# A change to a kernel

A Trainium2 kernel in Tile. Each change is traced through the code before it is run; then its result is given, and at the end why.

## The inputs

From the reference program:

~~~python
D_MODEL = 1024
BATCH = 1
SEQ = 256
DEPTH = 1
N_HEADS = 8
HEAD_DIM = 64
ATTN_WIDTH = N_HEADS * HEAD_DIM
MOBA_BLOCK = 256
MOBA_TOPK = 3
Q_CHUNK = 64
ROPE_THETA = 500000.0
ROT_DIM = HEAD_DIM // 4
CONV_GROUPS = 8
CONV_WIDTH = 512
CONV_K = 3
D_FF = 2816
FFN_CONV_K = 3
GATE_WIDTH = 2 * D_MODEL
IN_WIDTH = 3 * ATTN_WIDTH + 3 * CONV_WIDTH + GATE_WIDTH
DEEPNORM_ALPHA = (2.0 * DEPTH) ** 0.25
DEEPNORM_BETA = (8.0 * DEPTH) ** -0.25
LN_EPS = 1e-5
kernel_name = "hybrid_moba_shortconv_convffn_deepnorm"
_drawn_inputs = setup_inputs
def setup_inputs(seed: int = 0) -> dict:
    key = jax.random.key(seed)
    ks = jax.random.split(key, 16)
    f32 = jnp.float32
    nrm = lambda k, shape, s: jax.random.normal(k, shape, f32) * s
    return {
        "x": jax.random.normal(ks[0], (BATCH, SEQ, D_MODEL), f32),
        "positions": jnp.broadcast_to(jnp.arange(SEQ, dtype=jnp.int32), (BATCH, SEQ)),
        "w_in": nrm(ks[1], (DEPTH, D_MODEL, IN_WIDTH), D_MODEL ** -0.5),
        "b_gate": nrm(ks[2], (DEPTH, GATE_WIDTH), 0.1),
        "w_attn_out": nrm(ks[3], (DEPTH, ATTN_WIDTH, D_MODEL), ATTN_WIDTH ** -0.5),
        "conv_w_mix": nrm(ks[4], (DEPTH, CONV_K, CONV_WIDTH), CONV_K ** -0.5),
        "w_conv_out": nrm(ks[5], (DEPTH, CONV_WIDTH, D_MODEL), CONV_WIDTH ** -0.5),
        "w_o": nrm(ks[6], (DEPTH, D_MODEL, D_MODEL), DEEPNORM_BETA * D_MODEL ** -0.5),
        "ln1_g": 1.0 + nrm(ks[7], (DEPTH, D_MODEL), 0.02),
        "ln1_b": nrm(ks[8], (DEPTH, D_MODEL), 0.02),
        "w_up": nrm(ks[9], (DEPTH, D_MODEL, 2 * D_FF), D_MODEL ** -0.5),
        "conv_w_ffn": nrm(ks[10], (DEPTH, FFN_CONV_K, 2 * D_FF), FFN_CONV_K ** -0.5),
        "w_down": nrm(ks[11], (DEPTH, D_FF, D_MODEL), DEEPNORM_BETA * D_FF ** -0.5),
        "ln2_g": 1.0 + nrm(ks[12], (DEPTH, D_MODEL), 0.02),
        "ln2_b": nrm(ks[13], (DEPTH, D_MODEL), 0.02),
    }
def setup_inputs(seed=0):
    import zlib
    import numpy as np
    out = dict(_drawn_inputs(seed))
    spreads = {}
    factors = {'b_gate': 5.188, 'ln1_g': 2.749, 'ln1_b': 2.867, 'ln2_g': 2.891, 'ln2_b': 2.747}
    for name, (base, spread) in spreads.items():
        noise = np.random.default_rng([zlib.crc32(name.encode()), seed]).standard_normal(out[name].shape)
        drawn = base * np.exp(spread * noise) if base else spread * noise
        out[name] = __import__('jax').numpy.asarray(drawn.astype(out[name].dtype))
    for name, factor in factors.items():
        out[name] = (out[name] * factor).astype(out[name].dtype)
    return out
~~~

## The kernel

This version passes the check below. Parts that the changes do not touch are left out, as marked.

~~~python
import math
from contextlib import ExitStack
import concourse.bass as bass
import concourse.tile as tile
from concourse import mybir
from concourse._compat import with_exitstack
F32 = mybir.dt.float32
F32R = mybir.dt.float32r
BF16 = mybir.dt.bfloat16
I32 = mybir.dt.int32
U16 = mybir.dt.uint16
AF = mybir.ActivationFunctionType
ALU = mybir.AluOpType
P = 128
S = 256
D = 1024
KT = D // P
H = 8
HD = 64
AW = 512
CW = 512
DFF = 2816
NP = DFF // P
ALPHA = 2.0 ** 0.25
EPS = 1e-5
SCALE = 1.0 / math.sqrt(HD)
NEG = -1e30
INV_FREQ = [1.0, 0.1939227432012558, 0.03760603070259094, 0.007292664609849453,
            0.0014142135623842478, 0.00027424818836152554, 5.318295734468848e-05,
            1.0313385246263351e-05]
TWO_PI = 6.283185307179586
PI_LO = 3.1415925
MAGIC = 12582912.0
def two_pi_parts(n, bits):
    parts, rest = [], TWO_PI
    for _ in range(n):
        e = math.floor(math.log2(rest))
        q = 2.0 ** (e - bits + 1)
        c = math.floor(rest / q) * q
        parts.append(c)
        rest -= c
    parts.append(rest)
    return parts
CHUNK = 2048
PIECES = {0: (0, 512, 1280, 1792), 1: (0, 768, 1792)}
OFF_B, OFF_C, OFF_H, OFF_G = 3 * AW, 3 * AW + CW, 3 * AW + 2 * CW, 3 * AW + 3 * CW
TAIL = 8
LAST = 4
DOWN = {c: (2 * c - 8, 2 * c - 7) for c in range(4, 11)}
def plan():
    chunks, units, first = [], [], {}
    def chunk(*us):
        c, off = len(chunks), 0
        chunks.append([])
        for k, n, blocks in us:
            chunks[c].append(len(units))
            units.append((c, off, k, n, blocks))
            off += k * n
        assert off <= CHUNK
    def mark(name):
        first[name] = len(units)
    def cols(w, c0):
        chunk(*[(8, P, [(w, 0, 8, c0 + u * P, c0 + (u + 1) * P)]) for u in range(2)])
    def rows(w, k):
        chunk(*[(1, D, [(w, k + u, k + u + 1, 0, D)]) for u in range(2)])
    mark("qkv")
    for k in range(KT):
        chunk((1, S, [("xT", k, k + 1, 0, S)]),
              (2, 512, [("w_in", k, k + 1, 0, 1024)]),
              (1, 512, [("w_in", k, k + 1, 1024, 1536)]))
    for off in (OFF_H, OFF_C, OFF_B):
        mark(off)
        for half in range(2):
            chunk(*[(2, 512, [("w_in", k, k + 1, off, off + 512) for k in (4 * half + 2 * u, 4 * half + 2 * u + 1)])
                    for u in range(2)])
    for pr in range(8):
        mark(("g", pr))
        cols("w_in", OFF_G + pr * 256)
    for half in range(2):
        for nm in ("ao", "co"):
            mark((nm, half))
            chunk(*[(4, 256, [(nm, 0, 4, half * 512 + u * 256, half * 512 + u * 256 + 256)]) for u in range(2)])
    mark("wo")
    for k in range(0, 8, 2):
        rows("w_o", k)
    for c in range(NP // 2):
        mark(("up", c))
        for half in range(2):
            chunk(*[(2, 512, [("w_up", k, k + 1, a + (2 * c + i) * P, a + (2 * c + i + 1) * P)
                              for k in (4 * half + 2 * u, 4 * half + 2 * u + 1)
                              for i in range(2) for a in (0, DFF)]) for u in range(2)])
        for d in DOWN.get(c, ())[::2]:
            mark(("dn", d // 2))
            rows("w_dn", d)
    for d in range((NP - TAIL) // 2, NP // 2):
        if ("dn", d) not in first:
            mark(("dn", d))
            rows("w_dn", 2 * d)
    return chunks, units, first
def transfers(chunks, units):
    out, at = [], 0
    for c, us in enumerate(chunks):
        end = units[us[-1]][1] + units[us[-1]][2] * units[us[-1]][3]
        cuts = PIECES.get(c, (0, end))
        assert cuts[-1] == end
        out.append([])
        for a, b in zip(cuts, cuts[1:]):
            out[c].append((a, b, at))
            at += P * (b - a)
    return out
@with_exitstack
def layer_kernel(ctx: ExitStack, tc: tile.TileContext, x, wpack, cpack, ln1_g, ln1_b, ln2_g, ln2_b, out):
    nc = tc.nc
    cst = ctx.enter_context(tc.tile_pool(name="cst", bufs=1))
    big = ctx.enter_context(tc.tile_pool(name="big", bufs=1))
    wp = ctx.enter_context(tc.tile_pool(name="wp", bufs=1))
    tmp = ctx.enter_context(tc.tile_pool(name="tmp", bufs=1))
    psum = ctx.enter_context(tc.tile_pool(name="psum", bufs=4, space=bass.MemoryType.PSUM))
    single = ExitStack()
    ps_pool = single.enter_context(tc.tile_pool(name="qk", bufs=2, space=bass.MemoryType.PSUM))
    ctx.enter_context(tc.manual_schedule())
    def acc_bank(name):
        return psum.tile([P, 512], F32, tag="acc", name=name)
    def ps_bank(name):
        return ps_pool.tile([P, 512], F32, tag="ps", name=name)
    def scratch(shape, name, bufs=None, tag="scr"):
        return tmp.tile(shape, F32, tag=tag, name=name, bufs=bufs or 6)
    halves = None
    xr = None
    RAW_BUFS, HL_BUFS = 3, 9
    RAW_HOMES = {3: "d8", 4: "e8", 5: "rows", 6: "x"}
    EARLY = RAW_BUFS + len(RAW_HOMES)
    chunks, plan_units, U = plan()
    blocks = transfers(chunks, plan_units)
    units = [dict(chunk=c, off=off, shape=(k, n), h=None, l=None) for c, off, k, n, _ in plan_units]
    raws = []
    XR_CHUNK = 26
    def issue_dma(c):
        nonlocal xr
        while len(raws) <= c and len(raws) < len(chunks):
            i = len(raws)
            if i in RAW_HOMES:
                t = big.tile([P, CHUNK], F32, tag=RAW_HOMES[i], name=f"raw{i}")
            else:
                t = wp.tile([P, CHUNK], F32, tag="raw", name=f"raw{i}", bufs=RAW_BUFS)
            raws.append(t)
            for a, b, off in blocks[i]:
                nc.sync.dma_start(t[:, a:b], wpack[off:off + P * (b - a)].rearrange("(p n) -> p n", p=P))
            if i == XR_CHUNK:
                xr = big.tile([P, 2, D], F32, tag="x", name="xr")
                nc.sync.dma_start(xr, x[0].rearrange("(t p) d -> p t d", p=P))
    LAST_UNITS = [U[("dn", i // 2)] + i % 2 for i in range(NP - LAST, NP)]
    rowsum = cst.tile([P, LAST], F32, name="rowsum")
    unread = []
    def alloc(u, part, tag):
        k, n = units[u]["shape"]
        units[u][part] = wp.tile([P, k, n], F32R, tag=tag, name=f"{tag}{u}", bufs=HL_BUFS)
    def split_start(u):
        issue_dma(units[u]["chunk"] + RAW_BUFS - 1)
        alloc(u, "h", "wh")
        alloc(u, "l", "wl")
        return units[u]["h"], units[u]["l"]
    def split_h(u):
        issue_dma(units[u]["chunk"] + RAW_BUFS - 1)
        alloc(u, "h", "wh")
        nc.scalar.activation(units[u]["h"], raw_of(u), AF.Copy)
        if u in LAST_UNITS:
            j = LAST_UNITS.index(u)
            if j == 0:
                unread.append(scratch([P, 512], "unread"))
            nc.scalar.activation(unread[0], raw_of(u)[:, 0, 512:D], AF.Copy, accum_out=rowsum[:, j:j + 1])
    def split_l(u):
        alloc(u, "l", "wl")
        nc.vector.tensor_tensor(units[u]["l"], raw_of(u), units[u]["h"].bitcast(F32), op=ALU.subtract)
    def raw_of(u):
        un = units[u]
        k, n = un["shape"]
        return raws[un["chunk"]][:, un["off"]:un["off"] + k * n].rearrange("p (k n) -> p k n", k=k)
    def split_part(u, k0, k1, eng=None):
        un = units[u]
        hl_split(un["h"][:, k0:k1], un["l"][:, k0:k1], raw_of(u)[:, k0:k1], eng)
    def split(u, eng=None):
        if u < len(units) and units[u]["h"] is None:
            split_start(u)
            split_part(u, 0, units[u]["shape"][0], eng)
        elif u < len(units) and units[u]["l"] is None:
            split_l(u)
    def low(l, src, h):
        nc.vector.tensor_tensor(l, src, h.bitcast(F32), op=ALU.subtract)
    def hl_split(h, l, src, eng=None):
        nc.scalar.activation(h, src, AF.Copy)
        (eng or nc.vector).tensor_tensor(l, src, h.bitcast(F32), op=ALU.subtract)
    ident = cst.tile([P, P], F32, name="ident")
    nc.gpsimd.memset(ident, 0.0)
    nc.gpsimd.affine_select(out=ident, in_=ident, compare_op=ALU.not_equal, fill=1.0, base=0,
                            pattern=[[-1, P]], channel_multiplier=1)
    issue_dma(1)
    warm = acc_bank("warm")
    def warm_up(n):
        some = nc.const_aps.tensor(1.0, (P, P), BF16)
        for i in range(n):
            nc.tensor.matmul(warm[:, 0:P], some, some, start=True, stop=True)
    warm_up(31)
    mask = cst.tile([P, 384], F32, name="mask")
    for c in range(3):
        nc.gpsimd.memset(mask[:, c * P:(c + 1) * P], 0.0)
    nc.gpsimd.affine_select(out=mask[:, 256:384], in_=mask[:, 256:384], compare_op=ALU.is_ge, fill=NEG, base=0,
                            pattern=[[-1, P]], channel_multiplier=1)
    nc.gpsimd.affine_select(out=mask[:, 0:128], in_=mask[:, 0:128], compare_op=ALU.is_ge, fill=NEG, base=0,
                            pattern=[[-1, P]], channel_multiplier=1)
    MASK = [mask[:, 0:128], mask[:, 128:384]]
    PCOL = [slice(0, 128), slice(128, 384)]
    neghalf = cst.tile([P, 1], F32, name="neghalf")
    nc.gpsimd.memset(neghalf, -0.5)
    neghalf2 = cst.tile([P, 1], F32, name="neghalf2")
    ones32 = cst.tile([P, 2], F32, name="ones32")
    nc.gpsimd.memset(ones32, 1.0)
    ones = cst.tile([P, 2], F32R, name="ones")
    invf = cst.tile([P, 8], F32, name="invf")
    for i, f in enumerate(INV_FREQ):
        nc.gpsimd.memset(invf[:, i:i + 1], f)
    consts = cst.tile([P, 162], F32, name="consts")
    nc.sync.dma_start(consts, cpack)
    posi = consts[:, 160:162].bitcast(I32)
    xT = big.tile([P, KT, 2, S], F32R, tag="xT", name="xT")
    xh, xl = xT[:, :, 0], xT[:, :, 1]
    def w_ffn(tap, j):
        return consts[:, tap * 44 + j:tap * 44 + j + 1]
    def bias_gate(j):
        return consts[:, 132 + j:133 + j]
    def w_mix(tap, j):
        return consts[:, 148 + tap * 4 + j:149 + tap * 4 + j]
    cs = cst.tile([P, 2, 2, 8], F32, name="cs")
    RT = {}
    def rope_tables(part):
        if part == 2:
            nc.scalar.activation(cs, RT["r"], AF.Sin)
            return
        parts = two_pi_parts(6, 4)
        if part == 1:
            n, r = RT["n"], RT["r"]
            for c in parts[1:]:
                nc.vector.scalar_tensor_tensor(r, n, -c, r, op0=ALU.mult, op1=ALU.add)
            nc.vector.tensor_scalar(r[:, 0], r[:, 0], math.pi / 2, None, op0=ALU.add)
            nc.vector.tensor_scalar(r, r, PI_LO, -PI_LO, op0=ALU.min, op1=ALU.max)
            return
        posf = cst.tile([P, 2], F32, name="posf")
        nc.vector.tensor_copy(posf, posi)
        ang = cst.tile([P, 2, 8], F32, name="ang")
        nc.vector.tensor_tensor(ang, posf[:, :, None].to_broadcast([P, 2, 8]),
                                invf[:, None, :].to_broadcast([P, 2, 8]), op=ALU.mult)
        n = RT["n"] = cst.tile([P, 2, 2, 8], F32, name="nrev")
        r = RT["r"] = cst.tile([P, 2, 2, 8], F32, name="rrem")
        for f, ph in ((0, 0.25), (1, 0.0)):
            nc.vector.tensor_scalar(n[:, f], ang, 1.0 / TWO_PI, ph, op0=ALU.mult, op1=ALU.add)
        nc.vector.tensor_scalar(n, n, MAGIC, MAGIC, op0=ALU.add, op1=ALU.subtract)
        for f in range(2):
            nc.vector.scalar_tensor_tensor(r[:, f], n[:, f], -parts[0], ang, op0=ALU.mult, op1=ALU.add)
    def mm3(o, ah, al, bh, bl, start, stop):
        nc.tensor.matmul(o, ah, bh, start=start, stop=False)
        nc.tensor.matmul(o, ah, bl, start=False, stop=False)
        nc.tensor.matmul(o, al, bh, start=False, stop=stop)
    def unit_rows(u, k0, banks, ah, al, first, last, ts=(0, 1)):
        un = units[u]
        nk = un["shape"][0]
        for t in ts:
            for k in range(nk):
                mm3(banks[t], ah[:, k0 + k, t * P:(t + 1) * P], al[:, k0 + k, t * P:(t + 1) * P],
                    un["h"][:, k, :], un["l"][:, k, :], first and k == 0, last and k == nk - 1)
    def cols_wide(u, bank, b, n0=0):
        un = units[u]
        for k in range(un["h"].shape[1]):
            nc.tensor.matmul(bank, un["h"][:, k, n0:n0 + P], b[:, k].rearrange("p a s -> p (a s)"), start=k == 0, stop=False)
    def cols_narrow(u, bank, b, n0=0):
        un = units[u]
        nk = un["l"].shape[1]
        for k in range(nk):
            nc.tensor.matmul(bank[:, 0:S], un["l"][:, k, n0:n0 + P], b[:, k, 0], start=False, stop=k == nk - 1)
    def cols_pair(u, second, banks, b):
        cols_wide(u, banks[-1], b)
        if second:
            cols_narrow(u - 1, banks[0], b)
            cols_narrow(u, banks[1], b)
    LA = 4
    QK = [ps_pool.tile([P, 2, AW], F32, tag="qk", name=f"qk{t}") for t in range(2)]
    qkH = qkHT = None
    qkT = big.tile([P, 2, 2, KT, P], F32R, tag="b16", name="qkT")
    vpt = big.tile([P, 3584], F32R, tag="c16", name="vpt")
    vp = vpt[:, 0:2048].rearrange("p (t g n) -> p t g n", t=2, g=4)
    PT = vpt[:, 2048:3584].rearrange("p (a j n) -> p a j n", a=2, j=2)
    aT = yT = None
    def qk_plain(t, m):
        nonlocal qkH
        if qkH is None:
            qkH = big.tile([P, 2, 2, 2 * AW], U16, tag="rows", name="qkH")
        src = QK[t][:, m].bitcast(U16).rearrange("p (h d w) -> p w h d", d=HD, w=2)
        dst = qkH[:, t].rearrange("p w (m h d) -> p w m h d", m=2, d=HD)
        nc.scalar.activation(dst[:, :, m, :, 16:HD], src[:, :, :, 16:HD], AF.Copy)
    def rope(t):
        xv = QK[t].rearrange("p a (h d) -> p (a h) d", d=HD)[:, :, 0:16].rearrange("p h (i f) -> p h i f", i=2)
        a = scratch([P, 16, 2, 8], f"ra{t}")
        b = scratch([P, 16, 2, 8], f"rb{t}")
        co = cs[:, 0, t][:, None, None, :].to_broadcast([P, 16, 2, 8])
        si = cs[:, 1, t][:, None, None, :].to_broadcast([P, 16, 2, 8])
        nc.vector.tensor_tensor(a, xv, co, op=ALU.mult)
        nc.vector.tensor_tensor(b, xv, si, op=ALU.mult)
        nc.vector.tensor_tensor(a[:, :, 0, :], a[:, :, 0, :], b[:, :, 1, :], op=ALU.subtract)
        nc.vector.tensor_tensor(a[:, :, 1, :], a[:, :, 1, :], b[:, :, 0, :], op=ALU.add)
        dst = qkH[:, t].rearrange("p w (h d) -> p w h d", d=HD)[:, :, :, 0:16]
        nc.vector.tensor_copy(dst, a.rearrange("p h i f -> p (h i f)").bitcast(U16).rearrange("p (h d w) -> p w h d", d=16, w=2))
    def qk_transpose(t):
        nonlocal qkHT
        if qkHT is None:
            qkHT = big.tile([P, 2, 16, P], U16, tag="x", name="qkHT")
        nc.sync.dma_start_transpose(qkHT[:, t], qkH[:, t].rearrange("p w n -> p (w n)"))
    QW = {}
    def qk_words(e, t):
        w = QW[e, t] = scratch([P, 2, S], f"qw{e}{t}", tag="pr", bufs=2)
        src = qkHT[:, t].rearrange("p (w m g) q -> p w m (g q)", w=2, m=2)[:, :, :, e * 256:(e + 1) * 256]
        dst = w.rearrange("p m n -> p (m n)").bitcast(U16)
        if STEPS["qwE"][2 * e + t]:
            nc.vector.tensor_copy(dst.rearrange("p (m n w) -> p w m n", m=2, w=2), src)
        else:
            nc.scalar.activation(dst.rearrange("p (m n w) -> p m n w", m=2, w=2), src.rearrange("p w m n -> p m n w"), AF.Copy)
    def qk_part(a, e, t):
        return qkT[:, a, t].rearrange("p (m g) q -> p m (g q)", m=2)[:, :, e * 256:(e + 1) * 256]
    def qk_h(e, t):
        nc.scalar.activation(qk_part(0, e, t), QW[e, t], AF.Copy)
    def qk_l(e, t):
        low(qk_part(1, e, t), QW[e, t], qk_part(0, e, t))
    SB, SM, PR = {}, {}, {}
    def scores(ps):
        for p in ps:
            SB[p] = [ps_bank(f"s{p}_{j}") for j in range(2)]
        for t in range(2):
            n = (t + 1) * P
            for p in ps:
                for a, b in ((0, 0), (0, 1), (1, 0)):
                    for j in range(2):
                        hs = slice(j * HD, (j + 1) * HD)
                        o, k = SB[p][j][:, t * 256:t * 256 + n], qkT[hs, b, 0, 4 + p]
                        if t == 1:
                            o, k = o.rearrange("p (a n) -> p a n", a=2), qkT[hs, b, :, 4 + p]
                        nc.tensor.matmul(o, qkT[hs, a, t, p], k, start=a == b, stop=a == 1)
    def masked(p):
        st = tmp.tile([P, 16], F32, tag="st", name=f"st{p}", bufs=4)
        if p == 2:
            SM["late"] = big.tile([P, 2, 2, 384], F32, tag="rows", name="sm23")
        sm = scratch([P, 2, 384], f"sm{p}", tag="pr", bufs=2) if p < 2 else SM["late"][:, p - 2]
        for t in (1, 0):
            for j in range(2):
# ... lines 352 to 357 left out
    def exps(p):
        sm, st = SM[p]
        for t in range(2):
            for j in range(2):
                i = 2 * t + j
                nc.scalar.activation(sm[:, j, PCOL[t]], sm[:, j, PCOL[t]], AF.Exp, bias=st[:, 4 + i:5 + i],
                                     accum_out=st[:, 8 + i:9 + i])
        PR[p] = (sm, st)
    def normalize(p):
        pr, st = PR[p]
        nc.vector.reciprocal(st[:, 12:16], st[:, 8:12])
        for t in range(2):
            for j in range(2):
                i = 2 * t + j
                nc.vector.tensor_scalar(pr[:, j, PCOL[t]], pr[:, j, PCOL[t]], st[:, 12 + i:13 + i], None, op0=ALU.mult)
    def words(p):
        return PR[p][0].rearrange("p j n -> p (j n)").bitcast(U16).rearrange("p (n h) -> p h n", h=2)
    def probs_halves(p):
        nonlocal halves
        if p == 0:
            halves = big.tile([P, 2, 1536], U16, tag="x", name="halves")
        nc.vector.tensor_copy(halves[:, 0].rearrange("p (h n) -> p h n", h=2), words(p))
    def probs_T(p):
        nc.sync.dma_start_transpose(halves[:, 1].rearrange("p (m q) -> p m q", q=P), halves[:, 0])
    def probs_words(p):
        src = halves[:, 1].rearrange("p (h n) -> p h n", h=2)
        if STEPS["wE"][p]:
            nc.vector.tensor_copy(words(p), src)
        else:
            nc.scalar.activation(words(p).rearrange("p h n -> p n h"), src.rearrange("p h n -> p n h"), AF.Copy)
    def probs_h(p):
        nc.scalar.activation(PT[:, 0], PR[p][0], AF.Copy)
    def probs_l(p):
        low(PT[:, 1], PR[p][0], PT[:, 0])
    def attend(p):
        o = PR[p, "o"] = ps_bank(f"av{p}").rearrange("p (j s) -> p j s", j=2)
        for j in range(2):
            js = slice(j * P, (j + 1) * P)
            for a in range(2):
                nc.tensor.matmul(o[:, j], vp[:, 0, p, js], PT[:, a, j, 0:256], start=a == 0, stop=False)
            for a in range(2):
                nc.tensor.matmul(o[:, j, P:S], vp[:, 1, p, js], PT[:, a, j, 256:384], start=False, stop=a == 1)
    def attend_out(p):
        c = PR[p, "c"] = scratch([P, 2, S], f"ac{p}")
        nc.scalar.activation(c[0:HD], PR[p, "o"][HD:P], AF.Copy)
    def attend_sum(p):
        c, o = PR[p, "c"], PR[p, "o"]
        nc.vector.tensor_tensor(c[HD:P, 0], o[0:HD, 1], c[0:HD, 1], op=ALU.add)
        nc.vector.tensor_tensor(c[0:HD, 0], o[0:HD, 0], c[0:HD, 0], op=ALU.add)
    def attend_h(p):
        nonlocal aT
        if aT is None:
            aT = big.tile([P, 4, 2, S], F32R, tag="d8", name="aT")
        nc.scalar.activation(aT[:, p, 0, :], PR[p, "c"][:, 0], AF.Copy)
    def attend_l(p):
        low(aT[:, p, 1, :], PR[p, "c"][:, 0], aT[:, p, 0, :])
    beside = {}
    def at(u, part, f, *a):
        beside.setdefault(u, {}).setdefault(part, []).append((f, a))
    def at_once(u, part, f, *a):
        beside.setdefault(u, {}).setdefault(part, []).insert(0, (f, a))
    done = {"h": 0, "l": 0}
    SPLIT_LAST = U[("up", 0)]
    def slot(u, products=None):
# ... lines 422 to 439 left out
    def v_parts(t):
        o = vp[:, t].rearrange("p g (a d) -> p g a d", d=HD)
        return o[:, :, 0:4:2], o[:, :, 1:4:2], banks[2][t].rearrange("p (g j d) -> p g j d", g=4, j=2)
    def evac_v():
        for t in range(2):
            h, _, b = v_parts(t)
            nc.scalar.activation(h, b, AF.Copy)
    def v_low(t):
        h, l, b = v_parts(t)
        low(l, b, h)
    def open_ps():
        nonlocal ps_pool
        single.close()
        ps_pool = single.enter_context(tc.tile_pool(name="ps", bufs=4, space=bass.MemoryType.PSUM))
    C0 = U[OFF_H]
    STEPS = dict(vl=[3, 0],
# ... lines 456 to 490 left out
    AHEAD = list(zip(STEPS["lah"], STEPS["lal"]))
    def on(engine, step, f, *a):
        u, part = divmod(step, 2)
        at(C0 + u, (("act", "act2"), ("first", "dve"))[engine][part], f, *a)
# ... lines 495 to 520 left out
    def x_split(k):
        issue_dma(max(k + RAW_BUFS - 1, min(k, RAW_BUFS) + EARLY - 1))
        if k == 1:
            nc.vector.tensor_copy(xh[:, k, :], raws[k][:, 0:S])
            low(xl[:, k, :], raws[k][:, 0:S], xh[:, k, :])
        else:
            hl_split(xh[:, k, :], xl[:, k, :], raws[k][:, 0:S])
    def qkv_split(k):
        if k < KT:
            x_split(k)
            u = U["qkv"] + 3 * k + 1
            if k < 3:
                split_start(u)
                split_part(u, 0, 1)
                split_part(u, 1, 2)
            split(u)
            split(u + 1)
    def qkv_weights(k, m):
        ua, ub = (units[U["qkv"] + 3 * k + 1 + e] for e in range(2))
        return (ub["h"][:, 0, :], ub["l"][:, 0, :]) if m == 2 else (ua["h"][:, m, :], ua["l"][:, m, :])
    banks = [[QK[t][:, m] for t in range(2)] for m in range(2)] + [[acc_bank(f"v{t}") for t in range(2)]]
    def qkv_passes(k, m, ts, ps):
        wh, wl = qkv_weights(k, m)
        for t in ts:
            for p in ps:
                nc.tensor.matmul(banks[m][t], (xl if p == 2 else xh)[:, k, t * P:(t + 1) * P], wl if p == 1 else wh,
                                 start=k == 0 and p == 0, stop=k == KT - 1 and p == 2)
    def low_last(k, m):
        for p in (0, 2, 1):
            qkv_passes(k, m, (0, 1), (p,))
    w0, wh0, wl0 = (a[:, 0] for a in (raw_of(1), *split_start(1)))
    def first_q(c, ps):
        cc = slice(c * 256, c * 256 + 256)
        for p in ps:
            for t in range(2):
                nc.tensor.matmul(banks[0][t][:, cc], (xl if p == 2 else xh)[:, 0, t * P:(t + 1) * P],
                                 (wl0 if p == 1 else wh0)[:, cc], start=c == 0 and p == 0, stop=False)
# ... lines 558 to 594 left out
    CB = {}
    z16 = big.tile([P, 4096], U16, tag="e8", name="z16")
    b16 = big.tile([P, 4096], U16, tag="d8", name="b16")
    def planes(a):
        return a.rearrange("p (w n) -> p w n", w=2)
    def h_copy(t):
        CB["z", t] = scratch([P, 512], f"cz{t}")
        nc.scalar.activation(CB["z", t], CB["h"][t], AF.Copy)
    def z_mul(t):
        nc.vector.tensor_tensor(CB["z", t], CB["c"][t], CB["z", t], op=ALU.mult)
    def z_halves(t):
        dst, src = planes(z16[:, t * 1024:(t + 1) * 1024]), CB["z", t].bitcast(U16).rearrange("p (n w) -> p w n", w=2)
        if STEPS["zhE"][t]:
            nc.vector.tensor_copy(dst, src)
        else:
            nc.scalar.activation(dst, src, AF.Copy)
    def turn(t, a):
        nc.sync.dma_start_transpose(a[:, 2048:].rearrange("p (m t q) -> p m t q", t=2, q=P)[:, :, t], a[:, t * 1024:(t + 1) * 1024])
    def turned(a, pr):
        return planes(a[:, 2048:])[:, :, pr * 512:(pr + 1) * 512].rearrange("p w (e s) -> p w e s", e=2)
    def join(eng, dst, src):
        if eng:
            nc.vector.tensor_copy(dst, src)
        else:
            nc.scalar.activation(dst.rearrange("p w e s -> p e s w"), src.rearrange("p w e s -> p e s w"), AF.Copy)
    def conv1(pr):
        z = CB["z", "T", pr] = scratch([P, 2, S + 2], f"z{pr}", tag="z", bufs=1)
        nc.vector.memset(z[:, :, 0:2], 0.0)
        dst = z.rearrange("p e s -> p (e s)").bitcast(U16).rearrange("p (e s w) -> p w e s", e=2, w=2)[:, :, :, 2:S + 2]
        join(STEPS["c1E"][pr], dst, turned(z16, pr))
    def b_halves(t):
        nc.scalar.activation(planes(b16[:, t * 1024:(t + 1) * 1024]), CB["b"][t].bitcast(U16).rearrange("p (n w) -> p w n", w=2), AF.Copy)
        turn(t, b16)
    def b_words(pr):
        CB["b", pr] = scratch([P, 2, S], f"cb{pr}")
        dst = CB["b", pr].rearrange("p e s -> p (e s)").bitcast(U16).rearrange("p (e s w) -> p w e s", e=2, w=2)
        join(STEPS["bjE"][pr], dst, turned(b16, pr))
    def conv2_act(pr, e):
        if e == 0:
            CB["t", pr] = scratch([P, 2, S], f"ct{pr}")
        nc.scalar.activation(CB["t", pr][:, e], CB["z", "T", pr][:, e, 2:S + 2], AF.Copy, scale=w_mix(2, 2 * pr + e))
    def conv2_dve(pr, e):
        z, t = CB["z", "T", pr], CB["t", pr]
        for tap in (1, 0):
            nc.vector.scalar_tensor_tensor(t[:, e], z[:, e, tap:S + tap], w_mix(tap, 2 * pr + e), t[:, e],
                                           op0=ALU.mult, op1=ALU.add)
    def conv3(pr):
        t = CB["t", pr]
        nc.vector.tensor_tensor(t, CB["b", pr], t, op=ALU.mult)
    def conv4_act(pr):
        nonlocal yT
        if yT is None:
            yT = big.tile([P, 4, 2, S], F32R, tag="e8", name="yT")
        nc.scalar.activation(yT[:, 2 * pr:2 * pr + 2, 0, :], CB["t", pr], AF.Copy)
    def conv4_dve(pr):
        low(yT[:, 2 * pr:2 * pr + 2, 1, :], CB["t", pr], yT[:, 2 * pr:2 * pr + 2, 0, :])
# ... lines 651 to 665 left out
    GB = {}
    gates = None
    def gate_sum_act(j):
        g = GB["s", j] = scratch([P, S], f"gs{j}", tag="gs", bufs=3)
        nc.scalar.activation(g, GB[j][:, S:2 * S], AF.Copy)
    def gate_part(j):
        return gates[:, j % 8, j // 8, :]
    def gate_sum_dve(j):
        nonlocal gates
        if gates is None:
            gates = big.tile([P, 8, 2, S], F32, tag="b16", name="gates")
        nc.vector.tensor_tensor(gate_part(j), GB.pop(j)[:, 0:S], GB.pop(("s", j)), op=ALU.add)
    def gate(j):
        nc.scalar.activation(gate_part(j), gate_part(j), AF.Sigmoid, bias=bias_gate(j))
# ... lines 680 to 685 left out
    def two_units(u, names, home=acc_bank):
        banks = []
        for e in range(2):
            banks.append(home(names[e]))
            slot(u + e, lambda: cols_pair(u + e, e == 1, banks, xT))
        return banks
# ... lines 692 to 697 left out
    mT = big.tile([P, 2, KT, S], F32R, tag="c16", name="mT")
    single.close()
    pairs = ctx.enter_context(tc.tile_pool(name="pairs", bufs=2, space=bass.MemoryType.PSUM))
    def ps_pair(name):
        return pairs.tile([P, 2, 512], F32, tag="pair", name=name)
    M = {}
    def mix_act(i):
        t = M["t", i] = scratch([P, 2, S], f"m{i}")
        nc.scalar.activation(t, M[i][:, :, S:2 * S], AF.Copy)
    def mix_sum(i):
        t = M["t", i]
        nc.vector.tensor_tensor(t, M.pop(i)[:, :, 0:S], t, op=ALU.add)
    def mix_dve(i):
        t = M["t", i]
        nc.vector.tensor_tensor(t, gates[:, i], t, op=ALU.mult)
        nc.gpsimd.tensor_tensor(t[:, 0], t[:, 0], t[:, 1], op=ALU.add)
    def mix_h(i):
        nc.scalar.activation(mT[:, 0, i, :], M["t", i][:, 0], AF.Copy)
    def mix_l(i):
        low(mT[:, 1, i, :], M.pop(("t", i))[:, 0], mT[:, 0, i, :])
    Y0 = U[("ao", 0)]
    def mixed(i):
        M[i] = ps_pair(f"y{i}")
        half, e, n0 = i // 4, i // 2 % 2, i % 2 * P
        parts = [(U[("co", half)] + e, M[i][:, 1], yT, n0), (U[("ao", half)] + e, M[i][:, 0], aT, n0)]
        if i == 0:
            for part in parts:
                cols_wide(*part)
                cols_narrow(*part)
        else:
            for f in (cols_wide, cols_narrow):
                for part in parts:
                    f(*part)
# ... lines 731 to 739 left out
    ln1 = big.tile([P, 2, D], F32, tag="d8", name="ln1")
    for i, g in enumerate((ln1_g, ln1_b)):
        nc.gpsimd.dma_start(ln1[:, i, :], bass.AP(tensor=g.tensor, offset=g.offset, ap=[[0, P], [1, D]]))
    def norm_stats(r, stats, pieces):
        mv = tmp.tile([P, 4], F32, tag="mv", name="mv", bufs=4)
        nc.vector.bn_aggr(mv[:, 0:2], stats[:, 0:pieces, :])
        nc.gpsimd.tensor_tensor(mv[:, 3:4], mv[:, 1:2], neghalf, op=ALU.pow)
        return mv
    def norm_apply(o, r, mv, g, b):
        nc.vector.scalar_tensor_tensor(o, r, mv[:, 0:1], g, op0=ALU.subtract, op1=ALU.mult)
        nc.vector.scalar_tensor_tensor(o, o, mv[:, 3:4], b, op0=ALU.mult, op1=ALU.add)
    x1 = big.tile([P, 2, D], F32, tag="rows", name="x1")
    x1T = big.tile([P, KT, 2, S], F32R, tag="xT", name="x1T")
    def with_eps(stats):
        nc.vector.tensor_scalar(stats[:, 0, 2:3], stats[:, 0, 2:3], EPS * D, None, op0=ALU.add)
    def residual(t, nh, bank, res, r, stats, piece, c0, c1):
        nc.vector.scalar_tensor_tensor(r[:, c0:c1], res[:, t, c0:c1], ALPHA, bank[:, c0 - nh * 512:c1 - nh * 512],
                                       op0=ALU.mult, op1=ALU.add)
        nc.vector.bn_stats(stats[:, piece, :], r[:, c0:c1])
        if piece == 0:
            with_eps(stats)
    def norm1(t, r, stats):
        mv = norm_stats(r, stats, 2)
        for c in range(2):
            cc = slice(c * 512, (c + 1) * 512)
            norm_apply(x1[:, t, cc], r[:, cc], mv, ln1[:, 0, cc], ln1[:, 1, cc])
    def wo_rows(k, t, banks, nhs=(0, 1)):
        un = units[U["wo"] + k]
        for nh in nhs:
            mm3(banks[nh], mT[:, 0, k, t * P:(t + 1) * P], mT[:, 1, k, t * P:(t + 1) * P],
                un["h"][:, 0, nh * 512:(nh + 1) * 512], un["l"][:, 0, nh * 512:(nh + 1) * 512], k == 0, k == 7)
    r1 = [xr[:, t] for t in range(2)]
    st1 = [tmp.tile([P, 4, 6], F32, tag="stats", name=f"stats{t}", bufs=2) for t in range(2)]
    banks = [acc_bank(f"o0{nh}") for nh in range(2)]
    for k in range(8):
        slot(U["wo"] + k, lambda: wo_rows(k, 0, banks))
    for nh in range(2):
        residual(0, nh, banks[nh], xr, r1[0], st1[0], nh, nh * 512, nh * 512 + 512)
    norm1(0, r1[0], st1[0])
    nc.scalar.activation(neghalf2, neghalf, AF.Silu)
# ... lines 780 to 787 left out
    def x1_transpose(t, cs=(0, 1)):
        for c in cs:
            b = acc_bank(f"x1t{t}{c}")
            for j in range(4):
                nc.tensor.transpose(b[:, j * P:(j + 1) * P], x1[:, t, (4 * c + j) * P:(4 * c + j + 1) * P], ident)
            hl_split(x1T[:, 4 * c:4 * c + 4, 0, t * P:(t + 1) * P], x1T[:, 4 * c:4 * c + 4, 1, t * P:(t + 1) * P],
                     b.rearrange("p (j t) -> p j t", j=4))
    ln2 = big.tile([P, 2, D], F32, tag="e8", name="ln2")
    for i, g in enumerate((ln2_g, ln2_b)):
        nc.gpsimd.dma_start(ln2[:, i, :], bass.AP(tensor=g.tensor, offset=g.offset, ap=[[0, P], [1, D]]))
    FT = {}
    PB = {}
    def f_tile(i):
        g = i // 8
        if g not in FT:
            FT[g] = big.tile([P, 8, 2, S], F32R, tag=("b16", "c16", "b16")[g], name=f"f{g}")
        return FT[g][:, i % 8]
    def ffn1_act(i):
        PB["c", i] = [scratch([P, S], f"fc{i}_{a}", tag="fc", bufs=4) for a in range(2)]
        for a, j in ((0, i), (1, NP + i)):
            nc.scalar.activation(PB["c", i][a], PB[i][:, a * S:(a + 1) * S], AF.Copy, scale=w_ffn(2, j))
    def ffn1_dve(i):
        pb = PB[i]
        for a, j in ((0, i), (1, NP + i)):
            c = PB["c", i][a]
            nc.vector.scalar_tensor_tensor(c[:, 1:S], pb[:, a * S:a * S + S - 1], w_ffn(1, j), c[:, 1:S],
                                           op0=ALU.mult, op1=ALU.add)
            nc.vector.scalar_tensor_tensor(c[:, 2:S], pb[:, a * S:a * S + S - 2], w_ffn(0, j), c[:, 2:S],
                                           op0=ALU.mult, op1=ALU.add)
    def ffn2_act(i):
        PB["s", i] = scratch([P, S], f"fs{i}")
        nc.scalar.activation(PB["s", i], PB["c", i][0], AF.Silu)
    def ffn2_dve(i):
        PB["f", i] = scratch([P, S], f"ff{i}")
        nc.vector.tensor_tensor(PB["f", i], PB.pop(("s", i)), PB.pop(("c", i))[1], op=ALU.mult)
    def ffn3_act(i):
        nc.scalar.activation(f_tile(i)[:, 0, :], PB["f", i], AF.Copy)
    def ffn3_dve(i):
        ft = f_tile(i)
        nc.vector.tensor_tensor(ft[:, 1, :], PB.pop(("f", i)), ft[:, 0, :].bitcast(F32), op=ALU.subtract)
    UT = {}
    def rows_halves(c, t):
        if c not in UT:
            UT[c] = big.tile([P, 4096], U16, tag="d8" if c % 2 else "x", name=f"up16_{c}")
        half = UT[c][:, t * 1024:(t + 1) * 1024]
        nc.scalar.activation(half.rearrange("p (w n) -> p w n", w=2),
                             PB["rows", c][t].bitcast(U16).rearrange("p (n w) -> p w n", w=2), AF.Copy)
        turned = UT[c][:, 2048:4096].rearrange("p (m t q) -> p m t q", t=2, q=P)
        nc.sync.dma_start_transpose(turned[:, :, t], half)
    def rows_words(c, i):
        PB[2 * c + i] = scratch([P, 512], f"pb{2 * c + i}")
        src = UT[c][:, 2048:4096].rearrange("p (w i n) -> p i w n", w=2, i=2)[:, i]
        nc.vector.tensor_copy(PB[2 * c + i].bitcast(U16).rearrange("p (n w) -> p w n", w=2), src)
    def nothing(*_):
        pass
    def words(i):
        rows_words(i // 2, i % 2)
    def rows_act(c):
        for t in range(2):
            rows_halves(c, t)
    FFN = ((nothing, words), (ffn1_act, ffn1_dve), (ffn2_act, ffn2_dve), (ffn3_act, ffn3_dve), (rows_act, nothing))
    residual(1, 0, banks[0], xr, r1[1], st1[1], 0, 0, 512)
    x1_transpose(0)
    for k in range(4, 8):
        wo_rows(k, 1, banks, (1,))
    residual(1, 1, banks[1], xr, r1[1], st1[1], 1, 512, 1024)
    u0 = U[("up", 0)]
    def high(u):
        alloc(u, "h", "wh")
        nc.scalar.activation(units[u]["h"], raw_of(u), AF.Copy)
# ... lines 858 to 860 left out
    x1w = big.tile([P, 3, D], F32, tag="c16", name="x1w")
    x1H, x1HT = (x1w[:, i].bitcast(U16).rearrange("p (c n) -> p c n", c=2) for i in range(2))
    mv = norm_stats(r1[1], st1[1], 2)
    for c in range(2):
        cc = slice(c * 512, (c + 1) * 512)
        norm_apply(x1[:, 1, cc], r1[1][:, cc], mv, ln1[:, 0, cc], ln1[:, 1, cc])
        nc.scalar.activation(x1H[:, c].rearrange("p (w n) -> p w n", w=2),
                             x1[:, 1, cc].bitcast(U16).rearrange("p (n w) -> p w n", w=2), AF.Copy)
        nc.sync.dma_start_transpose(x1HT[:, c].rearrange("p (m q) -> p m q", q=P), x1H[:, c])
    high(u0 + 7)
    for v in range(4, 8):
        split_l(u0 + v)
    def x1_words(c):
        w32 = x1w[:, 2, c * 512:(c + 1) * 512]
        nc.scalar.activation(w32.bitcast(U16).rearrange("p (n w) -> p n w", w=2),
                             x1HT[:, c].rearrange("p (w n) -> p n w", w=2), AF.Copy)
        hl_split(x1T[:, 4 * c:4 * c + 4, 0, P:2 * P], x1T[:, 4 * c:4 * c + 4, 1, P:2 * P],
                 w32.rearrange("p (j t) -> p j t", j=4))
    def block_rows(c, v, t, bank):
        unit_rows(U[("up", c)] + v, 2 * v, {t: bank}, x1T[:, :, 0], x1T[:, :, 1], v == 0, v == 3, ts=(t,))
# ... lines 881 to 888 left out
    for part in ("h", "l"):
        for v in range(4):
            un = units[u0 + 4 + v]
            for k in range(2):
                for row in (0, 1) if part == "h" else (0,):
                    nc.tensor.matmul(first[1][:, 0], x1T[:, 2 * v + k, row, 0:P], un[part][:, k, :],
                                     start=part == "h" and v == k == row == 0, stop=part == "l" and v == 3 and k == 1)
    for c in range(2):
        x1_words(c)
# ... lines 898 to 908 left out
    def down(i, ts=(0, 1), nhs=(0, 1)):
        un = units[U[("dn", i // 2)] + i % 2]
        ft = f_tile(i)
        for t in ts:
            for nh in nhs:
                mm3(dacc[t][nh], ft[:, 0, t * P:(t + 1) * P], ft[:, 1, t * P:(t + 1) * P],
                    un["h"][:, 0, nh * 512:(nh + 1) * 512], un["l"][:, 0, nh * 512:(nh + 1) * 512],
                    i == 0, i == (NP - 1 if t == 0 else NP - LAST - 1 if nh else NP - TAIL - 1))
    def down_on(i, bank, c0, c1):
        un = units[U[("dn", i // 2)] + i % 2]
        ft = f_tile(i)
        for a, w in ((0, "h"), (0, "l"), (1, "h")):
            nc.tensor.matmul(bank, ft[:, a, P:2 * P], un[w][:, 0, c0:c1], start=False, stop=a == 1 and i == NP - 1,
                             skip_group_check=True)
# ... lines 923 to 931 left out
    def step(k, *stages):
        steps.setdefault(k, []).extend(stages)
    def tile_steps(k, i):
        for st in (1, 2, 3):
            step(k + st, (st, i))
# ... lines 937 to 946 left out
    def slot(k, stages):
        for st, i in stages:
            FFN[st][0](i)
        la = LA if k < 20 else LA + 1
        while done["h"] < min(len(seq), k + la + 2):
            split_h(seq[done["h"]][2])
            done["h"] += 1
        while done["l"] < min(len(seq), k + la + 1):
            split_l(seq[done["l"]][2])
            done["l"] += 1
        for st, i in stages:
            FFN[st][1](i)
# ... lines 959 to 981 left out
    sums = tmp.tile([P, 8], F32, tag="sums", name="sums", bufs=1)
    def seed(c, o, bank, cc):
        nc.vector.scalar_tensor_tensor(o, x1[:, 1, cc], ALPHA, bank, op0=ALU.mult, op1=ALU.add,
                                       accum_out=sums[:, c:c + 1] if c else None)
# ... lines 986 to 989 left out
    fs = big.tile([P, LAST, 2, P], F32, tag="d8", name="fs")
    for j in range(LAST):
        nc.scalar.activation(fs[:, j], f_tile(NP - LAST + j)[:, :, P:2 * P].bitcast(F32), AF.Copy, scale=rowsum[:, j:j + 1])
    def fs_add(a, b):
        nc.gpsimd.tensor_tensor(a, a, b, op=ALU.add)
# ... lines 995 to 998 left out
    fsr = big.tile([P, 2, P], F32R, tag="xT", name="fsr")
# ... lines 1000 to 1002 left out
    stats = tmp.tile([P, 4, 6], F32, tag="stats", name="rstats", bufs=2)
# ... lines 1004 to 1008 left out
    for c in range(2):
        cc = slice(c * 512, (c + 1) * 512)
        norm_apply(r0[:, cc], r0[:, cc], mv, ln2[:, 0, cc], ln2[:, 1, cc])
        for a in range(0, P, P // 2):
            nc.sync.dma_start(out[0, a:a + P // 2, cc], r0[a:a + P // 2, cc])
    mean = acc_bank("mean")
    for i in range(NP - TAIL, NP):
# ... lines 1016 to 1023 left out
    res = wp.tile([P, CHUNK], F32, tag="raw", name="res", bufs=RAW_BUFS)
    stats = tmp.tile([P, 4, 6], F32, tag="stats", name="rstats1", bufs=2)
    mv = tmp.tile([P, 4], F32, tag="mv", name="mv", bufs=4)
    def scaled(c):
        nc.vector.scalar_tensor_tensor(res[:, cols3[c]], tail_banks[c], sums[:, 4:5], ln2[:, 0, cols3[c]],
                                       op0=ALU.add, op1=ALU.mult)
# ... lines 1030 to 1040 left out
    for cc in (slice(0, 256), slice(256, 640), slice(640, D)):
        nc.vector.scalar_tensor_tensor(res[:, cc], res[:, cc], mv[:, 3:4], ln2[:, 1, cc], op0=ALU.mult, op1=ALU.add)
        nc.sync.dma_start(out[0, P:2 * P, cc], res[:, cc])
_INS = ['x', 'ln1_g', 'ln1_b', 'ln2_g', 'ln2_b']
def packed(inputs):
# ... lines 1046 to 1062 left out
def kernel(**inputs):
# ... lines 1064 to 1068 left out
    for name, a in {**{n: np.ascontiguousarray(inputs[n]) for n in _INS}, **packed(inputs)}.items():
        arrays[f"in_{name}"] = a
        aps[name] = nc.dram_tensor(f"in_{name}", a.shape, mybir.dt.from_np(a.dtype), kind="ExternalInput").ap()
    o = nc.dram_tensor("out_0", (1, S, D), F32, kind="ExternalOutput").ap()
# ... lines 1073 to 1077 left out
~~~

## The check

Each version is built for the chip and then run in the instruction-level simulator with its race detector on. The run must end, and the outputs must be finite and agree with the reference within bounds. A version can fail by a data race, a semaphore race, a deadlock, NaN or inf, wrong values, a read of memory that it has not written, or a refusal by the build. The simulator fills memory that was never written with NaN and refuses most reads of bytes that still belong to an earlier tile. Tile gives a tile its slot at its first write; tiles of one tag take their slots in the order in which the code first writes them, while other ready work may be reordered; a deadlock over slots is found when the kernel is built.

## Change 1, to the kernel above

~~~diff
--- before.py
+++ after.py
@@ -148,7 +148,9 @@
                 nc.sync.dma_start(t[:, a:b], wpack[off:off + P * (b - a)].rearrange("(p n) -> p n", p=P))
             if i == XR_CHUNK:
                 xr = big.tile([P, 2, D], F32, tag="x", name="xr")
-                nc.sync.dma_start(xr, x[0].rearrange("(t p) d -> p t d", p=P))
+                for t in range(2):
+                    for c in range(0, D, 512):
+                        nc.sync.dma_start(xr[:, t, c:c + 512], x[0, t * P:(t + 1) * P, c:c + 512])
     LAST_UNITS = [U[("dn", i // 2)] + i % 2 for i in range(NP - LAST, NP)]
     rowsum = cst.tile([P, LAST], F32, name="rowsum")
     unread = []
~~~

### Trace

1. The diff has one hunk, in `issue_dma`, under `if i == XR_CHUNK:`. One `nc.sync.dma_start` that filled `xr` (tag "x", `[P, 2, D]` F32) from `x[0]` becomes four, for t in 0..1 and c in 0, 512. Each writes `xr[:, t, c:c + 512]` from `x[0, t * P:(t + 1) * P, c:c + 512]`. No new tile, tag, PSUM bank or named semaphore appears.

2. Shapes and indices. x is (1, 256, 1024). The four trips are (t, c) = (0, 0): rows 0..127, columns 0..511; (0, 512): rows 0..127, columns 512..1023; (1, 0): rows 128..255, columns 0..511; (1, 512): rows 128..255, columns 512..1023. Each destination is [128, 512] and each source is [128, 512]. The old source `"(t p) d -> p t d"` with p=128 places row t*128+p at `xr[p, t, :]`. The new pieces place row t*128+p at `xr[p, t, c:c+512]`. The mapping is identical, and the union of pieces covers 2*1024 elements per partition with no overlap and no gap.

3. Does the loop variable harm anything? `for t in range(2)` rebinds `t`, which earlier in the function names the raw tile. Per trip of the while loop, `t` is assigned from `big.tile` or `wp.tile`, then `raws.append(t)`, then the `blocks[i]` loop reads `t[:, a:b]`. The `xr` block comes after that inner loop. The next trip (i = 27) rebinds `t` in either branch of `if i in RAW_HOMES` before reading it. `raws` holds the tile object, so rebinding does not alter it.

4. Does `c` harm anything? `c` is the parameter of `issue_dma`, and the loop condition is `while len(raws) <= c and len(raws) < len(chunks)`. The new `for c in range(0, D, 512)` rebinds that parameter. At i = 26 `raws` has 27 entries after the append. After the two loops c = 512, whatever it was at entry. The condition then reads `27 <= 512 and 27 < len(chunks)`.

5. How many chunks are there? `plan()` gives qkv 8; three offsets with two each, 6 (14); eight gate chunks (22); ao/co over two halves, 4 (26); wo 4 (30); so chunk 26 is the first wo chunk. The up part adds 11*2 = 22, and the down rows add 11, one for each d of 0..10 (DOWN yields c-4 for c = 4..10, that is 0..6, and the tail adds 7..10). The total is 63. The condition stays true until `len(raws)` is 63, so this one call issues chunks 26..62 instead of stopping at about 26.

6. What do those issues write? Chunks 27..62 all take `wp.tile([P, CHUNK], F32, tag="raw", ..., bufs=RAW_BUFS)` with three slots, and the DMA into each is its first write. Homes 3..6 and chunks 0..2 aside, raw chunks rotate through three slots: chunk 27 needs the slot of 24, 28 that of 25, 29 that of 26, 30 that of 27, and so on.

7. Who reads chunk 27 and frees its slot? The splits, `split_h`, `split_l` and `hl_split`, read `raw_of(u)`; they are written after this call. `split_h(u)` calls `issue_dma(chunk + RAW_BUFS - 1)` first, so with chunk 24 being split, 26 is issued; the reads of 24, 25 and 26 come later in the code. Chunk 27's DMA is now written before the first reads of chunk 24.

8. Does the order of writing matter? `tc.manual_schedule()` is entered, and first writes of one tag go in the code's order. All DMAs of `issue_dma` are on the queue of `nc.sync`. Chunk 27's first write waits for the release of 24, which comes from a ScalarE or VectorE read of raw24; those reads do not need chunk 27. Chunk 28 likewise waits for 25. So the weight chain alone could advance.

9. What else sits on that queue? Transposes are also `nc.sync.dma_start_transpose`: `qk_transpose`, `probs_T`, `turn`, `rows_halves`, `x1HT`. Those coming later in the code stand behind the DMAs of chunks 27..62. Chunk 62's DMA needs chunk 59's readers, the down splits. Their `wh`/`wl` tiles have `HL_BUFS` = 9 slots, freed only by the matmuls using earlier units. Down matmuls use `f_tile(i)`, which comes from `rows_words`, reading `UT[c]` after the `rows_halves` transpose. That transpose waits in the queue behind chunk 62's load, closing a cycle: load, split slot, down matmul, f tile, transpose, load. The `x1HT` transpose closes a shorter cycle with the up units in the same way.

10. Could reordering rescue it? First writes of the "raw" tag keep their order, and the release of those slots depends on work behind the queue; with a manual schedule the printed code shows nothing that lifts transposes over earlier loads. If a transpose were lifted, data would still be right, since `raws` is indexed by chunk.

11. Weighing: the data mapping of `xr` is sound, so wrong values are not expected. The rebound `c` runs the prefetch out to chunk 62, and the slot and queue cycle is met on every in-order schedule. A deadlock over slots is the forecast.

Verdict before the run: it deadlocks (chance of passing: 7 in 100).

### Result

The version deadlocked.

~~~text
DeadlockException: Deadlock detected!
Tile raw37_1384 (needed by I-1385, InstDMACopy from kernel.py::148) is waiting for a slot of tag 'raw' of pool 'wp' (bufs=3); all of that tag's slots are held by raw34_1378, raw35_1380, raw36_1382.
If the tiles on a line above must be live at the same time, raise bufs= for their tag or give some of them another tag.
  line 1075, in kernel: with tile.TileContext(nc) as tc:
~~~

## Trying a fix

Steps 4 and 5 found this fault: the inner loop rebinds `c`, the bound of `while len(raws) <= c`. The message shows the runaway prefetch: raw37 wants a slot of tag 'raw' (bufs=3) while raw34, raw35 and raw36 hold all three. The repair must leave `c` untouched.

~~~diff
--- before.py
+++ after.py
@@ -149,7 +149,7 @@
             if i == XR_CHUNK:
                 xr = big.tile([P, 2, D], F32, tag="x", name="xr")
-                for t in range(2):
-                    for c in range(0, D, 512):
-                        nc.sync.dma_start(xr[:, t, c:c + 512], x[0, t * P:(t + 1) * P, c:c + 512])
+                for xt in range(2):
+                    for x0 in range(0, D, 512):
+                        nc.sync.dma_start(xr[:, xt, x0:x0 + 512], x[0, xt * P:(xt + 1) * P, x0:x0 + 512])
     LAST_UNITS = [U[("dn", i // 2)] + i % 2 for i in range(NP - LAST, NP)]
     rowsum = cst.tile([P, LAST], F32, name="rowsum")
~~~

With fresh loop names, the bound keeps the caller's value, so each call stops at the chunk it asked for and the order of loads and transposes returns to that of the passing version. The four pieces cover `xr` once, with the same row mapping. The remaining risk is three more DMAs on the sync queue and several waits for readers of `xr`; both look harmless, since Tile tracks each piece. Chance of passing: 95 in 100.

The patched version passed the check.

The pass confirms that fresh loop names cure the fault: `c` keeps the caller's value, the four pieces of `xr` stay and nothing of the change is given up. It proves neither the cycle behind the stall nor anything on a chip, where the patched version was not run. No order is added beyond the change's own three extra loads.

## Why change 1 failed

The deciding rule comes from the code: a loop inside `issue_dma` must leave the bound `c`, which the enclosing `while` tests, at the caller's value. Before the change no loop there assigned `c`; the inner loop used `a`, `b` and `off`, so each call stopped at the chunk its caller asked for. That bound kept later transposes on the `nc.sync` queue ahead of loads whose slots depend on them.

On a chip. The build stops while the instructions are being ordered, so no program exists and nothing reaches a chip.

The trace in hindsight. Step 4 decided it, and the count of 63 chunks in step 5 holds. Step 9 traces its long cycle from "chunk 62's load", but the build stops 25 loads earlier, among the up chunks. The cycle it calls "shorter", through `x1HT` and the up units, is likely the one met. Step 8's "the weight chain alone could advance" holds only to raw36. The result shows for step 10 that no reordering rescued the build; the message names only the 'raw' slots, so the part that the transposes play is inferred from the code. How the splits are ordered beside the up products rests partly on left-out lines.

To carry over. When a loop is added inside a function, check that its variables do not overwrite a name whose old value is still needed, such as the parameter that an outer `while` tests. If one does, count how many tiles the outer loop would now write against their slots and the queue behind them.
